# A change to a kernel

A Trainium2 kernel in Tile. Each change is traced through the code before it is run; then its result is given, and at the end why.

## The inputs

From the reference program:

~~~python
D_MODEL = 2048
BATCH = 1
SEQ = 512
DEPTH = 1
N_HEADS = 16
QK_NOPE_DIM = 128
QK_ROPE_DIM = 64
QK_HEAD_DIM = QK_NOPE_DIM + QK_ROPE_DIM
V_HEAD_DIM = 128
Q_LORA_RANK = 512
KV_LORA_RANK = 512
ROPE_THETA = 10000.0
Q_BLOCK = 128
POOL_WINDOWS = (2, 4, 8, 16)
POOL_GROUPS = 4
POOL_GROUP_DIM = D_MODEL // 8
POOL_WIDTH = POOL_GROUPS * POOL_GROUP_DIM
N_BRANCHES = 2
D_FF = (8 * D_MODEL + 3 * 256 - 1) // (3 * 256) * 256
EPS = 1e-6
IN_SPLITS = (Q_LORA_RANK, KV_LORA_RANK, QK_ROPE_DIM, POOL_WIDTH, N_BRANCHES * D_MODEL)
D_IN = sum(IN_SPLITS)
kernel_name = "hybrid_pool_mla_gated_block"
_drawn_inputs = setup_inputs
def setup_inputs(seed: int = 0) -> dict:
    key = jax.random.key(seed)
    ks = jax.random.split(key, 24)
    def w(k, shape, fan_in):
        return jax.random.normal(k, shape, jnp.float32) * fan_in ** -0.5
    def gain(k, shape):
        return 1.0 + 0.02 * jax.random.normal(k, shape, jnp.float32)
    L = DEPTH
    return {
        "x": jax.random.normal(ks[0], (BATCH, SEQ, D_MODEL), jnp.float32),
        "positions": jnp.broadcast_to(jnp.arange(SEQ, dtype=jnp.int32), (BATCH, SEQ)),
        "attn_norm_g": gain(ks[1], (L, D_MODEL)),
        "w_in": w(ks[2], (L, D_MODEL, D_IN), D_MODEL),
        "b_gate": 0.02 * jax.random.normal(ks[3], (L, N_BRANCHES * D_MODEL), jnp.float32),
        "q_a_norm_g": gain(ks[4], (L, Q_LORA_RANK)),
        "w_q_b": w(ks[5], (L, Q_LORA_RANK, N_HEADS * QK_HEAD_DIM), Q_LORA_RANK),
        "kv_a_norm_g": gain(ks[6], (L, KV_LORA_RANK)),
        "w_kv_b": w(ks[7], (L, KV_LORA_RANK, N_HEADS * (QK_NOPE_DIM + V_HEAD_DIM)), KV_LORA_RANK),
        "q_norm_g": gain(ks[8], (L, QK_HEAD_DIM)),
        "k_norm_g": gain(ks[9], (L, QK_HEAD_DIM)),
        "w_attn_o": w(ks[10], (L, N_HEADS * V_HEAD_DIM, D_MODEL), N_HEADS * V_HEAD_DIM),
        "w_pool_grp": w(ks[11], (L, POOL_GROUPS, POOL_GROUP_DIM, POOL_GROUP_DIM), POOL_GROUP_DIM),
        "pool_scale": gain(ks[12], (L, POOL_GROUPS, POOL_GROUP_DIM)),
        "w_pool_o": w(ks[13], (L, POOL_WIDTH, D_MODEL), POOL_WIDTH),
        "w_out": w(ks[14], (L, D_MODEL, D_MODEL), D_MODEL),
        "ffn_norm_g": gain(ks[15], (L, D_MODEL)),
        "w_ffn_gate": w(ks[16], (L, D_MODEL, D_FF), D_MODEL),
        "w_ffn_up": w(ks[17], (L, D_MODEL, D_FF), D_MODEL),
        "w_ffn_down": w(ks[18], (L, D_FF, D_MODEL), D_FF),
    }
def setup_inputs(seed=0):
    import zlib
    import numpy as np
    out = dict(_drawn_inputs(seed))
    spreads = {}
    factors = {'attn_norm_g': 5.137,
     'b_gate': 8.0,
     'q_a_norm_g': 23.265,
     'kv_a_norm_g': 23.655,
     'q_norm_g': 21.419,
     'k_norm_g': 22.076,
     'pool_scale': 16.274,
     'ffn_norm_g': 14.948}
    for name, (base, spread) in spreads.items():
        noise = np.random.default_rng([zlib.crc32(name.encode()), seed]).standard_normal(out[name].shape)
        drawn = base * np.exp(spread * noise) if base else spread * noise
        out[name] = __import__('jax').numpy.asarray(drawn.astype(out[name].dtype))
    for name, factor in factors.items():
        out[name] = (out[name] * factor).astype(out[name].dtype)
    return out
~~~

## The kernel

This version passes the check below. Parts that the changes do not touch are left out, as marked.

~~~python
import math
from contextlib import ExitStack
import concourse.bass as bass
import concourse.tile as tile
from concourse import mybir
from concourse._compat import with_exitstack
F32 = mybir.dt.float32
F32R = mybir.dt.float32r
I32 = mybir.dt.int32
AF = mybir.ActivationFunctionType
ALU = mybir.AluOpType
AX = mybir.AxisListType
S = 512
NT = S // 128
D = 2048
KT = D // 128
NH = 16
NPAIR = NH // 2
# ... lines 19 to 25 left out
V_G1, V_GQA, V_GKVA, V_BG, V_PS, V_G2, V_GQ, V_GK = 0, 16, 20, 24, 56, 64, 80, 81
N_VEC = 82
RAW_BUFS, WSP_BUFS = 3, 5
WS_BUFS = 5
# ... lines 30 to 32 left out
    def __init__(self, ap, n, piece):
        self.ap, self.n = ap, n
        self.pieces = [Piece(self, o, piece) for o in range(0, n, piece)]
class Piece:
    def __init__(self, unit, off, n):
        self.unit, self.off, self.n = unit, off, n
        self.first, self.last = None, -1
        self.beside = False
# ... lines 41 to 45 left out
    def __init__(self, run, i):
        self.run, self.first, self.last, self.unit = run, i, -1, None
class Program:
    def __init__(self):
        self.items, self.pieces, self.before, self.after = [], [], {}, {}
    def item(self, run, pieces=(), post=(), pre=()):
# ... lines 52 to 65 left out
    def emit(self, load, split, start):
        units = list(dict.fromkeys(p.unit for p in self.pieces if p.unit))
        place = {u: n for n, u in enumerate(units)}
        nu = npc = cur = 0
        def load_next():
            nonlocal nu
            load(units[nu])
            nu += 1
        start(load_next)
        for i, run in enumerate(self.items):
# ... lines 76 to 87 left out
            run()
            for f in self.after.get(i, ()):
                f()
        for i in sorted(k for k in self.after if k >= len(self.items)):
# ... lines 92 to 98 stand in the diff
    ctx.enter_context(tc.manual_schedule(engines={mybir.EngineType.PE}))
    const = ctx.enter_context(tc.tile_pool(name="const", bufs=1))
    slots = ctx.enter_context(tc.tile_pool(name="slots", bufs=36))
# ... lines 102 to 107 stand in the diff
    BANKS = {"a": 2, "b": 2, "c": 3, "d": 1}
    def slot(dt=F32, name="s"):
        return slots.tile([128, 2, 512], dt, name=name, tag="s")
    def ps(tag):
        return psum.tile([128, 512], F32, name="ps" + tag, tag=tag, bufs=BANKS[tag])
    def tmp(w=512):
        return work.tile([128, 528], F32, name="tmp", tag="tmp", bufs=6)[:, :w]
    def pair_tile():
        return work.tile([128, 256], F32, name="pt", tag="pt", bufs=2)
    def rope_tile():
        return work.tile([128, NT, 128], F32, name="rt", tag="rt", bufs=2)
    ntag = [0]
    def small(shape, bufs=1, tag=None):
# ... lines 121 to 124 left out
    def split(hi, lo, src, scale=None):
# ... lines 126 to 133 left out
        u.raw = stage.tile([128, 1024], F32, name="raw", tag="raw", bufs=RAW_BUFS)
# ... lines 135 to 137 left out
        p.t = stage.tile([128, 2, 512], F32R, name="wsp", tag="wsp", bufs=WSP_BUFS)
        raw = p.unit.raw[:, p.off:p.off + p.n]
# ... lines 140 to 144 left out
    def mm3(o, w_h, w_l, a_h, a_l, start, stop, onto=False):
        for w, a, first, last in ((w_h, a_h, start, False), (w_h, a_l, False, False), (w_l, a_h, False, stop)):
            pe.matmul(o, w, a, start=first, stop=last, skip_group_check=onto)
    prog = Program()
    def gemm(units, rhs, tags, post, pre=(), hooks=None, nm=4, last=False, ahead=None, tail=None):
        acc = []
# ... lines 151 to 170 left out
        lead = pre(nk - 1) if callable(pre) else ()
# ... lines 172 to 177 left out
    def column(units, rhs, tag, post, pre=()):
        acc = []
# ... lines 180 to 196 left out
    def units_of(w, g, n):
        return [w[g, u] for u in range(n)]
# ... lines 199 to 210 left out
    def vcol(i):
        return vecs[:, i:i + 1]
    def rsqrt(o, in_):
        pool.tensor_tensor(out=o, in0=in_, in1=mhalf[:, :o.free_size()], op=ALU.pow)
    def token_sums(o, acc, tag):
        box = []
        def run():
            box.append(ps(tag))
            for t in range(NT):
                pe.matmul(box[0][:, 2 * t:2 * t + 2], acc[:, t * 128:(t + 1) * 128], ones[:, 0:2],
                          start=True, stop=True)
        def post():
            dve.tensor_copy(o, box[0][:, 0:2 * NT].rearrange("p (t two) -> p t two", two=2)[:, :, 0])
        return run, post
    def token_bc(o, v, tag, make=None):
        dg = [None]
        def prepare():
            dg[0] = make() if make else tmp()
            for t in range(NT):
                dve.tensor_scalar(out=dg[0][:, t * 128:(t + 1) * 128], in0=ident, scalar1=v[:, t:t + 1],
                                  scalar2=None, op0=ALU.mult)
        def run():
            p = ps(tag)
            pe.matmul(p, ones, dg[0], start=True, stop=True)
            dve.tensor_copy(o, p)
        return prepare, run
    def mean_square(s, n):
        dve.tensor_scalar(out=s, in0=s, scalar1=1.0 / n, scalar2=EPS, op0=ALU.mult, op1=ALU.add)
    def square_sum(acc, src, first):
        if first:
            act.activation(out=acc, in_=src, func=AF.Square)
        else:
# ... lines 243 to 248 stand in the diff
    xk = {}
    def load_x(k):
        if k % 2 == 0:
            pair = slot(F32, "xk")
            xk[k], xk[k + 1] = pair[:, 0, :], pair[:, 1, :]
        nc.sync.dma_start(xk[k], xT[k])
    def make_h(k):
        if k and k + 3 < KT:
            load_x(k + 3)
        h = slot(F32R, "hT")
        split(h[:, 0, :], h[:, 1, :], xk[k], vcol(V_G1 + k))
        hT.append(h)
# ... lines 261 to 271 stand in the diff
    inv_bc = small([128, 512], tag="bc")
    s_q, s_kv = small([128, NT]), small([128, NT])
    def x_factor():
        run, post = token_sums(t4, xacc, "b")
# ... lines 276 to 282 left out
    def low_rank_factor(s, ssq, tag):
        run, post = token_sums(s, ssq, tag)
# ... lines 285 to 292 left out
    def start(load_next):
        act.copy(out=mhalf[:, 0:1], in_=mhalf[:, 0:1])
        pw = ps("b")
        for _ in range(WARM):
# ... lines 297 to 304 left out
        for d, s_ in ((ident, ident_d), (cnt, cnt_d), (mask, mask_d), (posi, pos), (freq, freq_d), (rg, rgain)):
            nc.sync.dma_start(d, s_)
    gemm([wcq[0, 0][:, 0:1], wcq[0, 0][:, 1:2]] + units_of(wcq, 0, 8)[1:], h_of, SETS[0],
# ... lines 308 to 315 stand in the diff
    def kr_post(acc):
        krT[0] = slot()[:, 0, :]
        act.copy(out=krT[0], in_=acc)
    def kr_transpose():
# ... lines 320 to 322 left out
        for t in range(NT):
            act.activation(out=kr0[:, t, :], in_=p[:, t * 128:t * 128 + 64], func=AF.Copy, scale=invx[:, t:t + 1])
            dve.scalar_tensor_tensor(out=kr0[:, t, :], in0=p[:, t * 128 + 64:(t + 1) * 128], scalar=invx[:, t:t + 1],
# ... lines 326 to 332 stand in the diff
                return
            us = []
            for a in acc:
                u = tmp(528)
# ... lines 337 to 339 left out
            for m, u in enumerate(us):
# ... lines 341 to 354 left out
                s2 = slot(F32R, "pl")
                split(s2[:, 0, :], s2[:, 1, :], pl)
                pooled[2 * g + j] = s2
        return post
    def group_product(g, tags):
# ... lines 360 to 366 stand in the diff
    for p in kr_pieces:
        p.beside = True
    def kr_step(j):
        def run():
# ... lines 371 to 373 left out
            for b in range(8):
                k = 8 * j + b
                w = kr_pieces[j].t[:, b // 4, b % 4 * 128:(b % 4 + 1) * 128]
                if k:
                    pe.matmul(o[0:64], w[:, 0:64], h_of(k)[:, 1, :], start=False, stop=False)
                pe.matmul(o, w, h_of(k)[:, 0, :], start=k == 0, stop=k == KT - 1)
                if not k:
                    pe.matmul(o[0:64], w[:, 0:64], h_of(k)[:, 1, :], start=False, stop=False)
# ... lines 382 to 395 stand in the diff
    def gate_post(half, j):
        def post(acc, m):
            g = tmp()
            dve.tensor_tensor(out=g, in0=acc[m], in1=inv_bc, op=ALU.mult)
# ... lines 400 to 408 stand in the diff
        def rt():
            idx[0] += 1
            return regs[idx[0] % len(regs)].rearrange("p (t d) -> p t d", d=32)
        def ts(in0, s1, op0, s2=None, op1=None):
# ... lines 413 to 439 left out
        rest = ang
# ... lines 441 to 459 left out
        fs = tt(fa, fb, ALU.add)
        qs = rnd(fs, 0.25)
        fs = tt(fs, qs, ALU.subtract)
# ... lines 463 to 501 left out
    junk = []
# ... lines 503 to 536 left out
        def run():
            box.append(ps("a"))
            for k in range(4):
                mm3(box[0][:, 0:384], cq[k][:, 0, tok], cq[k][:, 1, tok], P.wq[k].h(slice(0, 384)),
                    P.wq[k].l(slice(0, 384)), k == 0, k == 3)
# ... lines 542 to 558 left out
        def run():
            box.append(ps("c"))
            for j in range(2):
                pe.transpose(box[0][:, j * 128:(j + 1) * 128], src[t][:, j * 128:(j + 1) * 128], ident)
# ... lines 563 to 571 left out
        def run():
            box.append(ps("c"))
            src = P.kr if c else P.qr
            for t in range(NT):
                pe.transpose(box[0][:, t * 128:(t + 1) * 128], src[:, t, :], ident)
# ... lines 577 to 625 left out
        def post():
            if t == 0:
                P.vh, P.vl = (slot(F32R, n).rearrange("p a (b d) -> p (a b) d", d=256) for n in ("Vh", "Vl"))
            split(P.vh[:, t, :], P.vl[:, t, :], box[0][:, 0:256], s_kv[:, t:t + 1])
# ... lines 630 to 663 left out
        def run():
            box.append(ps("c"))
            for j in range(i + 1):
                pe.transpose(box[0][:, j * 128:(j + 1) * 128], P.st[h, i][:, j * 128:(j + 1) * 128], ident)
# ... lines 668 to 675 left out
    def pv_item(P, h):
        dc = slice(h * 128, (h + 1) * 128)
        box = []
        def run():
            box.append(ps("a"))
            for j in range(NT):
                c = slice(j * 128, 512)
                mm3(box[0][:, c], P.vh[:, j, dc], P.vl[:, j, dc], P.PT[0][j // 2][:, j % 2, c],
                    P.PT[1][j // 2][:, j % 2, c], j == 0, j == NT - 1)
        def post():
            o = tmp()
            act.copy(out=o, in_=box[0])
# ... lines 688 to 694 stand in the diff
        def fetch(m=m, pg=pg):
            pg.append(tmp())
            nc.sync.dma_start(pg[0], G_d[0][m])
        def post(acc, m=m, pg=pg):
# ... lines 699 to 705 stand in the diff
        head_items.append([lambda t=t: q_item(P0, t)])
        if t:
            head_items[-1].append(lambda t=t: tr_item(P0, t - 1, P0.tq, 0))
    head_items.append([lambda: tr_item(P0, 3, P0.tq, 0), lambda: k_item(P0, 0), lambda: rope_item(P0, 0)])
    for t in range(1, 4):
        head_items.append([lambda t=t: k_item(P0, t)])
    head_items.append([lambda: tr_item(P0, 0, P0.tk, 1), lambda: v_item(P0, 0)])
    for t in range(1, 4):
        head_items.append([lambda t=t: tr_item(P0, t, P0.tk, 1), lambda t=t: v_item(P0, t)])
    def run_all(fs):
# ... lines 716 to 732 stand in the diff
    def fill_step():
        if nfill[0] < len(fill):
# ... lines 735 to 779 left out
        s2 = slot(F32R, "aT")
# ... lines 781 to 783 left out
    for j in range(4):
# ... lines 785 to 790 left out
        def post(acc, m, j=j, pgs=pgs):
# ... lines 792 to 794 left out
            s2 = slot(F32R, "mixT")
# ... lines 796 to 802 left out
                r.append((4, fetch))
            return r
# ... lines 805 to 983 stand in the diff
        x2 = {}
        tiles = (2 * j, 2 * j + 1, HK + 2 * j, HK + 2 * j + 1)
# ... lines 986 to 992 left out
        def post(acc, m, j=j, x2=x2, tiles=tiles, later=later):
# ... lines 994 to 1014 left out
        def hook(steps, n):
            def run():
                for f in steps[:n]:
                    f()
                del steps[:n]
            return lambda: prog.item(run)
        hooks = {}
        if j:
            hooks = {k: hook(before, 2) for k in (range(2, 14, 2) if j < 3 else range(4, 9))}
        if j == 3:
            hooks[9] = lambda: prog.item(lambda: macros[0].load("11"))
            hooks[10] = lambda: prog.item(lambda: [macros[0].load("s1"), macros[0].prepare(1)])
            hooks[11] = lambda: prog.item(lambda: macros[0].prepare(5))
        before = later
# ... lines 1029 to 1055 stand in the diff
            o = os[j]
            o.t, o.b = slot(F32, "t"), slot(F32, "b")
            for a in range(2):
# ... lines 1059 to 1061 left out
        for j, o in enumerate(os):
            w = o.steps()
            if j < 3:
# ... lines 1065 to 1102 stand in the diff
    pi = Fraction(314159265358979323846264338327950288419716939937510582097494459, 10 ** 62)
    f = Fraction(2) ** k / (2 * pi)
    f -= round(f)
# ... lines 1106 to 1108 left out
def kernel(x, positions, attn_norm_g, w_in, b_gate, q_a_norm_g, w_q_b, kv_a_norm_g, w_kv_b,
# ... lines 1110 to 1114 left out
    def tiled(w, n=512):
        k, m = w.shape
        return np.ascontiguousarray(w.reshape(k // 256, 2, 128, m // n, n).transpose(3, 0, 2, 1, 4))
    def columns(w):
        k, m = w.shape
        return np.ascontiguousarray(w.reshape(k // 1024, 8, 128, m // 128, 128).transpose(3, 0, 2, 1, 4))
    x, positions, w_in = np.asarray(x), np.asarray(positions), np.asarray(w_in)[0]
    ins = {}
    ins["xT"] = np.ascontiguousarray(x[0].T).reshape(KT, 128, 512)
    ins["pos"] = np.ascontiguousarray(positions[0].reshape(NT, 128).T)
    ins["wcq"] = tiled(w_in[:, 0:512])
# ... lines 1126 to 1133 stand in the diff
    wkv = np.asarray(w_kv_b)[0].reshape(4, 128, NPAIR, 2, 2, 128)
    ins["wkv"] = np.ascontiguousarray(wkv.transpose(2, 4, 1, 0, 3, 5).reshape(NPAIR, 2, 128, 4, 256))
    ins["wao"] = tiled(np.asarray(w_attn_o)[0])
    order = [t for j in range(4) for t in (2 * j, 2 * j + 1, 8 + 2 * j, 9 + 2 * j)]
    ins["wo"] = tiled(np.ascontiguousarray(np.asarray(w_out)[0].reshape(D, KT, 128)[:, order]).reshape(D, D))
# ... lines 1139 to 1141 left out
    ins["wdp"] = np.stack([tiled(w[:768]) for w in wd])
# ... lines 1143 to 1164 left out
~~~

## The check

Each version is built for the chip and then run in the instruction-level simulator with its race detector on. The run must end, and the outputs must be finite and agree with the reference within bounds. A version can fail by a data race, a semaphore race, a deadlock, NaN or inf, wrong values, a read of memory that it has not written, or a refusal by the build. The simulator fills memory that was never written with NaN and refuses most reads of bytes that still belong to an earlier tile. Tile gives a tile its slot at its first write; tiles of one tag take their slots in the order in which the code first writes them, while other ready work may be reordered; a deadlock over slots is found when the kernel is built.

## Change 1, to the kernel above

~~~diff
--- before.py
+++ after.py
@@ -92,7 +92,7 @@
             for f in self.after[i]:
                 f()
 @with_exitstack
-def hybrid_block(ctx, tc, xT, pos, wcq, wckv, wkr, wu, wgp, wga, wgrp, wpo, wq, wkv, wao, wo,
+def hybrid_block(ctx, tc, xT, pos, wcq, wckv, wkr, wu, wgp0, wgp, wga, wga3, wgrp, wpo, wq, wkv, wao, wo,
                  wg, wup, wdp, wds, vec, rgain, ident_d, mask_d, freq_d, cnt_d, out):
     nc = tc.nc
     act, dve, pool, pe = nc.scalar, nc.vector, nc.gpsimd, nc.tensor
@@ -102,6 +102,8 @@
     dram = ctx.enter_context(tc.tile_pool(name="dram", bufs=1, space=bass.MemoryType.DRAM))
     psum = ctx.enter_context(tc.tile_pool(name="psum", bufs=2, space=bass.MemoryType.PSUM))
     phase = ExitStack()
+    keep_ctx = ExitStack()
+    keep = keep_ctx.enter_context(tc.tile_pool(name="keep", bufs=1))
     stage = phase.enter_context(tc.tile_pool(name="stage", bufs=1))
     work = phase.enter_context(tc.tile_pool(name="work", bufs=1))
     SETS = ("aacc", "bbcd")
@@ -243,6 +245,238 @@
             sq = tmp()
             act.activation(out=sq, in_=src, func=AF.Square)
             dve.tensor_tensor(out=acc, in0=acc, in1=sq, op=ALU.add)
+    HK = KT // 2
+    LO, HI = slice(0, 256), slice(256, 512)
+    class Run:
+        def __init__(self):
+            self.loads, self.steps, self.extra = [], [], {}
+        def macro(self, m):
+            n = len(self.loads)
+            self.loads.extend((m, x) for x in LOADS)
+            for i in m.order:
+                self.steps.append((m, i, n + NEED[i]))
+        def plain(self, m):
+            for u in range(m.nu):
+                self.loads.append((m, u))
+                self.steps.append((m, u, len(self.loads)))
+        def spread(self, first, count, work):
+            for n, f in enumerate(work):
+                self.extra.setdefault(first + n * count // len(work), []).append(f)
+        def load_to(self, n):
+            while self.nload < min(len(self.loads), n):
+                m, x = self.loads[self.nload]
+                m.load(x)
+                self.nload += 1
+        def emit(self, lead, nload=0, nprep=0):
+            self.nload = nload
+            for n, (m, i, _) in enumerate(self.steps):
+                while nprep < min(len(self.steps), n + min(lead, n + 1) + 1):
+                    mm, ii, need = self.steps[nprep]
+                    self.load_to(need + 3)
+                    mm.prepare(ii)
+                    nprep += 1
+                m.product(i)
+                late, deferred[:] = deferred[:], []
+                m.post(i)
+                for f in self.extra.get(n, []) + late:
+                    f()
+            for f in deferred:
+                f()
+            deferred.clear()
+    T = {}
+    class Operands:
+        def __init__(self, key, j, top, bot, temp, skip=()):
+            self.skip = skip
+            self.T, self.j, self.t, self.b, self.temp = T.setdefault(key, {}), j, top, bot, temp
+        def difference(self):
+            self.d = self.temp("d")
+            dve.tensor_tensor(out=self.d[:, :, LO], in0=self.t[:, :, HI], in1=self.t[:, :, LO], op=ALU.subtract)
+        def sums(self):
+            t, b, d = self.t, self.b, self.d
+            dve.tensor_tensor(out=d[:, :, HI], in0=b[:, :, HI], in1=d[:, :, LO], op=ALU.subtract)
+            dve.tensor_tensor(out=d[:, :, LO], in0=t[:, :, HI], in1=b[:, :, HI], op=ALU.subtract)
+            dve.tensor_tensor(out=b[:, :, LO], in0=b[:, :, LO], in1=d[:, :, HI], op=ALU.subtract)
+        def part(self, i):
+            x, c = {1: (self.t, LO), 5: (self.d, LO), 2: (self.b, LO),
+                    6: (self.d, HI), 7: (self.d, LO), 3: (self.b, HI), 4: (self.b, LO)}[i]
+            r = slot(F32R, "T")
+            split(r[:, :, LO], r[:, :, HI], x[:, :, c])
+            self.T[i, self.j] = r
+        def steps(self):
+            return [self.difference] + [lambda i=i: self.part(i) for i in (1, 5, 2) if i not in self.skip] + [self.sums] + \
+                [lambda i=i: self.part(i) for i in (6, 7, 3, 4) if i not in self.skip]
+    def slot_temp(name):
+        return slot(F32, name)
+    ORDER, FIRST = (1, 5, 6, 2, 7, 3, 4), (1, 5, 2, 6, 7, 3, 4)
+    LOADS = ("11", "s1", "12", "s3", "22")
+    NEED = {1: 1, 5: 2, 6: 2, 2: 3, 7: 4, 3: 4, 4: 5}
+    depth, nraw = [WS_BUFS], [0]
+    def raw_tile():
+        nraw[0] += 1
+        if depth[0] < WS_BUFS and nraw[0] % 7 >= 4:
+            return fast[0].tile([128, 1024], F32, name="raw", tag="raw", bufs=3)
+        return slot(F32, "raw").rearrange("p a n -> p (a n)")
+    acts = {}
+    def load_acts(dst, f):
+        pool.dma_start(dst, F_d[f])
+    def load_act(f):
+        r = acts[f] = slot(F32R, "ff")
+        load_acts(r[:, 1, :].bitcast(F32), f)
+    def split_act(f):
+        r = acts[f]
+        split(r[:, 0, :], r[:, 1, :], r[:, 1, :].bitcast(F32))
+    deferred = []
+    class Macro:
+        def __init__(self, key, blocks, first=False, early=()):
+            self.key, self.blocks, self.early = key, blocks, early
+            self.order = FIRST if first else ORDER
+            self.raw, self.s, self.ps = {}, {}, {}
+        def load(self, name):
+            r = raw_tile()
+            def part(b, a):
+                return self.blocks(b, a).rearrange("p a n -> p (a n)")
+            first, second = {"s1": ((2, 1), (2, 2)), "s3": ((1, 1), (2, 1))}.get(name) or ((int(name[0]), int(name[1])), None)
+            nc.sync.dma_start(r, part(*first))
+            if second:
+                pool.dma_start(r, part(*second), accum_op=ALU.add)
+            self.raw[name] = r
+        def prepare(self, i):
+            raw = self.raw
+            if i == 6:
+                dve.tensor_tensor(out=raw["11"], in0=raw["s1"], in1=raw["11"], op=ALU.add)
+            elif i == 3:
+                dve.tensor_tensor(out=raw["12"], in0=raw["12"], in1=raw["11"], op=ALU.add)
+            src = raw[{1: "11", 6: "11", 2: "12", 7: "s3", 5: "s1", 4: "22", 3: "12"}[i]]
+            self.s[i] = split_unit(src, i in self.early)
+        def operand(self, i, k):
+            return T[self.key][i, k // 2][:, k % 2, :].rearrange("p (a n) -> p a n", a=2)
+        def product(self, i):
+            first = i in (1, 5)
+            if first:
+                self.ps[i] = ps("a" if i == 1 else "d")
+            o = self.ps[{2: 1, 7: 6, 4: 6}.get(i, i)]
+            h, l = self.s[i]
+            t = [self.operand(i, k) for k in range(HK)]
+            for k in range(HK):
+                pe.matmul(o.rearrange("p (a n) -> p a n", a=2), h[:, k * 128:(k + 1) * 128], t[k],
+                          start=k == 0 and first, stop=False, skip_group_check=not first)
+            for k in range(HK):
+                pe.matmul(o[:, LO], l[:, k * 128:(k + 1) * 128], t[k][:, 0, :], start=False, stop=k == HK - 1,
+                          skip_group_check=not first)
+        def fold(self, o, bank):
+            u = fast[0].tile([128, 256], F32, name="u", tag="u", bufs=2)
+            act.copy(out=u, in_=bank[:, HI])
+            dve.tensor_tensor(out=o, in0=bank[:, LO], in1=u, op=ALU.add)
+        def post(self, i):
+            if i == 1:
+                self.ps[6] = ps("b")
+                act.activation(out=self.ps[6], in_=self.ps[1], func=AF.Copy, scale=-1.0)
+            elif i == 5:
+                self.p5 = fast[0].tile([128, 512], F32, name="p5", tag="p5", bufs=1)
+                act.copy(out=self.p5, in_=self.ps[5])
+            elif i == 6:
+                self.ps[3] = ps("c")
+                act.activation(out=self.ps[3], in_=self.ps[6], func=AF.Copy, scale=-1.0)
+            elif i == 2:
+                self.gu = fast[0].tile([128, 2, 512], F32, name="gu", tag="gu", bufs=2)
+                self.fold(self.gu[:, 0, LO], self.ps[1])
+            elif i == 7:
+                self.w = wide("w")
+                dve.tensor_tensor(out=self.w[:, 1, :], in0=self.ps[6], in1=self.p5, op=ALU.add)
+            elif i == 3:
+                w = self.w
+                dve.tensor_tensor(out=w[:, 0, :], in0=self.ps[3], in1=self.p5, op=ALU.subtract)
+                dve.tensor_tensor(out=self.gu[:, :, HI], in0=w[:, :, LO], in1=w[:, :, HI], op=ALU.add)
+            else:
+                self.fold(self.gu[:, 1, LO], self.ps[6])
+            self.done(i, self.gu if i in (2, 3, 4) else None)
+    fast = [None]
+    def wide(name):
+        return fast[0].tile([128, 2, 512], F32, name=name, tag="w", bufs=1)
+    def split_unit(src, early=False):
+        if early:
+            h, l = (slot(F32R, "ws0").rearrange("p a n -> p (a n)") for _ in range(2))
+        else:
+            r = fast[0].tile([128, 2, 1024], F32R, name="ws", tag="ws", bufs=depth[0])
+            h, l = r[:, 0, :], r[:, 1, :]
+        split(h, l, src)
+        return h, l
+    class Gates(Macro):
+        def __init__(self, half, w, m, m0):
+            super().__init__("h", lambda b, a: w[m + b - 1, a - 1])
+            self.half, self.m, self.m0 = half, m, m + m0
+        def operand(self, i, k):
+            if i <= 3:
+                return hT[k + (HK if i > 1 else 0)][:, :, HI if i == 3 else LO]
+            return super().operand(i, k)
+        def done(self, i, g):
+            for a in {3: (0,), 4: (1,)}.get(i, ()):
+                m = self.m0 + a
+                dve.tensor_tensor(out=g[:, a, :], in0=g[:, a, :], in1=inv_bc, op=ALU.mult)
+                def last(a=a, m=m):
+                    act.activation(out=g[:, a, :], in_=g[:, a, :], func=AF.Sigmoid, bias=vcol(V_BG + 16 * self.half + m))
+                    nc.sync.dma_start(G_d[self.half][m], g[:, a, :])
+                deferred.append(last)
+    class GateUp(Macro):
+        def __init__(self, f):
+            super().__init__("x", lambda b, a: (wg, wup)[b - 1][f, a - 1], f == 0, (1, 5) if f == 0 else ())
+            self.f = f
+        def done(self, i, g):
+            if i == 3:
+                dve.tensor_tensor(out=g[:, 0, :], in0=g[:, 0, :], in1=inv2_bc, op=ALU.mult)
+            elif i == 4:
+                act.activation(out=g[:, 0, :], in_=g[:, 0, :], func=AF.Silu)
+                def last():
+                    dve.tensor_tensor(out=g[:, 1, :], in0=g[:, 0, :], in1=g[:, 1, :], op=ALU.mult)
+                    nc.sync.dma_start(F_d[self.f], g[:, 1, :])
+                deferred.append(last)
+    class Down(Macro):
+        def __init__(self, key, w, j, last):
+            super().__init__(key, lambda b, a: w[2 * j + b - 1, a - 1], j == 0)
+            self.j, self.last = j, last
+        def done(self, i, g):
+            if i == 1 and self.last:
+                self.x = slot(F32, "xr")
+                nc.sync.dma_start(self.x, X2_d[2 * self.j:2 * self.j + 2].rearrange("a p n -> p a n"))
+            for a, c in {2: ((0, LO),), 3: ((0, HI), (1, HI)), 4: ((1, LO),)}.get(i, ()):
+                dve.tensor_tensor(out=g[:, a, c], in0=g[:, a, c], in1=inv2_bc[:, c], op=ALU.mult)
+                if self.last:
+                    dve.tensor_tensor(out=g[:, a, c], in0=g[:, a, c], in1=self.x[:, a, c], op=ALU.add)
+            k = 2 * self.j
+            if i == 4 and not self.last:
+                deferred.append(lambda: pool.dma_start(X2_d[k:k + 2].rearrange("a p n -> p a n"), g, accum_op=ALU.add))
+            elif i == 4:
+                nc.sync.dma_start(out[k + 1], g[:, 1, :])
+            elif i == 3 and self.last:
+                nc.sync.dma_start(out[k], g[:, 0, :])
+    class Plain:
+        def __init__(self, w, j, f0, nu, tags):
+            self.w, self.j, self.f0, self.nu, self.tags = w, j, f0, nu, tags
+            self.raw, self.s, self.acc = {}, {}, []
+        def load(self, u):
+            r = raw_tile()
+            nc.sync.dma_start(r, self.w[self.j, u].rearrange("p a n -> p (a n)"))
+            self.raw[u] = r
+        def prepare(self, u):
+            self.s[u] = split_unit(self.raw[u])
+        def product(self, u):
+            if not u:
+                self.acc = [ps(t) for t in self.tags]
+            h, l = self.s[u]
+            for k in (2 * u, 2 * u + 1):
+                a = acts[self.f0 + k]
+                for m in range(4):
+                    c = slice((k % 2) * 512 + m * 128, (k % 2) * 512 + (m + 1) * 128)
+                    mm3(self.acc[m], h[:, c], l[:, c], a[:, 0, :], a[:, 1, :], k == 0, k == 2 * self.nu - 1)
+        def post(self, u):
+            if u < self.nu - 1:
+                return
+            for a in range(2):
+                o = fast[0].tile([128, 2, 512], F32, name="gu", tag="gu", bufs=2)
+                for b in range(2):
+                    dve.tensor_tensor(out=o[:, b, :], in0=self.acc[2 * a + b], in1=inv2_bc, op=ALU.mult)
+                k = 4 * self.j + 2 * a
+                deferred.append(lambda o=o, k=k: pool.dma_start(X2_d[k:k + 2].rearrange("a p n -> p a n"), o, accum_op=ALU.add))
     hT = []
     xacc, lrsq = slot(), slot()
     xacc = xacc[:, 0, :]
@@ -261,11 +495,22 @@
     def h_of(k):
         return hT[k]
     cq, ckv = [], []
+    LR_d = dram.tile([16, 128, 2, 512], F32, name="LR_d")
+    nspill = [0]
+    def spill(parts, c):
+        pool.dma_start(LR_d[nspill[0]], c.bitcast(F32))
+        parts.append(nspill[0])
+        nspill[0] += 1
+    def fetch_back(parts):
+        for i, n in enumerate(parts):
+            c = slot(F32R, "lr")
+            pool.dma_start(c.bitcast(F32), LR_d[n])
+            parts[i] = c
     def low_rank_post(parts, ssq, gcol):
         def post(acc, m):
             c = slot(F32R, "lr")
             split(c[:, 0, :], c[:, 1, :], acc[m], vcol(gcol + m))
-            parts.append(c)
+            spill(parts, c)
             square_sum(ssq, acc[m], m == 0)
         return post
     invx, invx2, t4 = small([128, NT]), small([128, NT]), small([128, NT])
@@ -308,8 +553,6 @@
          low_rank_post(cq, lrsq[:, 0, :], V_GQA), ahead=make_h,
          hooks={k: (lambda k=k: prog.item(lambda: square_sum(xacc, xk[k - 1], k == 1))) for k in range(1, KT - 1)})
     prog.item(lambda: [square_sum(xacc, xk[k], False) for k in (KT - 2, KT - 1)])
-    gemm(units_of(wckv, 0, 8), h_of, SETS[1], low_rank_post(ckv, lrsq[:, 1, :], V_GKVA),
-         hooks={5: lambda: prog.item(lambda: rope_tables())})
     kr0 = slot()[:, 0, 0:256].rearrange("p (t d) -> p t d", d=64)
     kss = small([128, NT])
     krT = [None]
@@ -326,7 +569,7 @@
                                      in1=kr0[:, t, :], op0=ALU.mult, op1=ALU.add)
             sq = tmp(64)
             act.activation(out=sq, in_=kr0[:, t, :], func=AF.Square, accum_out=kss[:, t:t + 1])
-    pooled, z = {}, {}
+    pooled, zs = {}, []
     def pool_post(g2):
         def post(acc, m):
             if m < 3:
@@ -360,7 +603,7 @@
         def post(acc, m):
             s2 = slot(F32R, "z")
             split(s2[:, 0, :], s2[:, 1, :], acc[m], vcol(V_PS + 2 * g + m))
-            z[2 * g + m] = s2
+            spill(zs, s2)
         gemm([wgrp[g]], lambda k: pooled[2 * g + k], tags, post, nm=2)
     kr_acc = []
     kr_pieces = Unit(wkr, 1024, 512).pieces
@@ -382,14 +625,34 @@
         return run
     for j in range(2):
         prog.item(kr_step(j), [kr_pieces[j]], [(0, lambda: kr_post(kr_acc[0]))] if j else ())
+    xops = [None] * 4
+    def x_fetch(j):
+        o = xops[j] = Operands("h", j, slot(F32, "t"), slot(F32, "b"), slot_temp, (1, 2, 3))
+        for a in range(2):
+            nc.sync.dma_start(o.t[:, a, :], xT[2 * j + a])
+            nc.sync.dma_start(o.b[:, a, :], xT[HK + 2 * j + a])
+    def x_scale(j):
+        o = xops[j]
+        for r, k0 in ((o.t, 2 * j), (o.b, HK + 2 * j)):
+            for a in range(2):
+                dve.tensor_scalar(out=r[:, a, :], in0=r[:, a, :], scalar1=vcol(V_G1 + k0 + a), scalar2=None, op0=ALU.mult)
+    def x_work(j):
+        fs = [lambda: x_fetch(j), lambda: x_scale(j)]
+        fs += [lambda n=n: xops[j].steps()[n]() for n in range(6)]
+        return fs
+    def spaced(fs, at):
+        return {k: (lambda f=f: prog.item(f)) for k, f in zip(at, fs)}
     gemm(units_of(wu, 0, 8), h_of, SETS[0], pool_post(0), hooks={
         1: x_factor,
         3: lambda: low_rank_factor(s_q, lrsq[:, 0, :], "b"),
-        4: lambda: low_rank_factor(s_kv, lrsq[:, 1, :], "b"),
         5: lambda: prog.item(bc_prepare),
         7: lambda: prog.item(bc_run),
+        8: lambda: prog.item(lambda: rope_tables()),
         9: lambda: prog.item(kr_transpose)})
-    gemm(units_of(wu, 1, 8), h_of, SETS[1], pool_post(1))
+    gemm(units_of(wu, 1, 8), h_of, SETS[1], pool_post(1), hooks=spaced(x_work(0), (1, 4, 6, 8, 10, 12, 13, 14)))
+    groups = {6: lambda: group_product(0, "bb"), 8: lambda: group_product(1, "bb"), 11: lambda: group_product(2, "bb"),
+              14: lambda: group_product(3, "bb")}
+    gemm(units_of(wckv, 0, 8), h_of, SETS[0], low_rank_post(ckv, lrsq[:, 1, :], V_GKVA), hooks=groups)
     G_d = [dram.tile([KT, 128, 512], F32, name=f"G{i}_d") for i in range(2)]
     P_d = dram.tile([KT, 128, 512], F32, name="P_d")
     A_d = dram.tile([KT, 128, 512], F32, name="A_d")
@@ -400,9 +663,9 @@
             act.activation(out=g, in_=g, func=AF.Sigmoid, bias=vcol(V_BG + 16 * half + 4 * j + m))
             nc.sync.dma_start(G_d[half][4 * j + m], g)
         return post
-    tabq, tabk_ = work.tile([128, NT, 128], F32, name="tabq", tag="tabq", bufs=1), []
+    tabq, tabk_ = keep.tile([128, NT, 128], F32, name="tabq", tag="tabq", bufs=1), []
     posf = small([128, NT])
-    kr = work.tile([128, NT, 64], F32, name="kr", tag="kr", bufs=1)
+    kr = keep.tile([128, NT, 64], F32, name="kr", tag="kr", bufs=1)
     def rope_registers():
         regs = [sl[:, a, c * 128:(c + 1) * 128] for sl in (slot() for _ in range(4)) for a in range(2) for c in range(4)]
         idx = [0]
@@ -688,7 +951,7 @@
             nc.sync.dma_start(A_d[2 * P.p + h], o)
         prog.item(run, (), [(0, post)])
     def z_of(k):
-        return z[k]
+        return zs[k]
     fill = []
     for m in range(KT):
         pg = []
@@ -699,7 +962,41 @@
             dve.tensor_tensor(out=pg[0], in0=acc, in1=pg[0], op=ALU.mult)
             nc.sync.dma_start(P_d[m], pg[0])
         fill += column([wpo[m]], z_of, "d", post, [(0, fetch)])
-    gates = [(half, j) for half in range(2) for j in range(4)]
+    plan = {k: [] for k in range(15)}
+    for k, f in zip((0, 1, 2, 2, 3, 3, 4, 4), x_work(1)):
+        plan[k].append(f)
+    for k, f in zip((4, 6, 7, 7, 8, 8, 9, 9), x_work(2)):
+        plan[k].append(f)
+    for k, f in zip((9, 11, 12, 12, 13, 13, 14, 14), x_work(3)):
+        plan[k].append(f)
+    hooks = {k: (lambda fs=fs: prog.item(lambda: [f() for f in fs])) for k, fs in plan.items() if fs}
+    def with_factor(f):
+        def run():
+            low_rank_factor(s_kv, lrsq[:, 1, :], "a")
+            f()
+        return run
+    hooks[1] = with_factor(hooks[1])
+    hooks[5] = lambda: prog.item(norm_terms)
+    gemm(units_of(wgp0, 0, 8), h_of, SETS[1], gate_post(0, 0), hooks=hooks)
+    prog.emit(load_unit, split_piece, start)
+    phase.close()
+    phase = ExitStack()
+    depth[0] = 3
+    fast[0] = phase.enter_context(tc.tile_pool(name="fastg", bufs=1, reuse_waits="tile"))
+    E = mybir.EngineType
+    phase.enter_context(tc.manual_schedule(engines={E.PE, E.Activation, E.DVE}))
+    run = Run()
+    for half, w, m0, n in ((0, wgp, 4, 12), (1, wga, 0, 12)):
+        for m in range(0, n, 2):
+            run.macro(Gates(half, w, m, m0))
+    run.emit(2)
+    phase.close()
+    phase = ExitStack()
+    stage = phase.enter_context(tc.tile_pool(name="stage1", bufs=1, reuse_waits="tile"))
+    work = phase.enter_context(tc.tile_pool(name="work1", bufs=1, reuse_waits="tile"))
+    depth[0] = WS_BUFS
+    prog = Program()
+    junk[:] = []
     P0 = Pair(0)
     head_items = []
     for t in range(4):
@@ -716,17 +1013,14 @@
         for f in fs:
             f()
     head_items[-1].append(lambda: rope_item(P0, 1))
-    for n, (half, j) in enumerate(gates):
-        hooks = {}
-        if n == 0:
-            hooks = {6: lambda: group_product(0, "bb"),
-                     8: lambda: group_product(1, "bb"), 11: lambda: group_product(2, "bb"),
-                     14: lambda: group_product(3, "bb")}
-        if n == 2:
-            hooks = {4: lambda: prog.item(norm_terms)}
-        if n == len(gates) - 1:
-            hooks = {3 + i: (lambda fs=fs: run_all(fs)) for i, fs in enumerate(head_items)}
-        gemm(units_of((wgp, wga)[half], j, 8), h_of, SETS[n % 2], gate_post(half, j), hooks=hooks)
+    def restart(load_next):
+        load_next()
+        load_next()
+        junk.append(tmp())
+        for parts in (cq, ckv, zs):
+            fetch_back(parts)
+    gemm(units_of(wga3, 0, 8), h_of, SETS[1], gate_post(1, 3),
+         hooks={3 + i: (lambda fs=fs: run_all(fs)) for i, fs in enumerate(head_items)})
     ROUND = ("V1 S00 S02 q0 S01 T00 q1 S03 rq0 rq1 q2 q3 S10 rq2 T02 T01 f k0 T03 rq3 S11 k1 "
              "S12 rk0 V0 rk1 k2 Rq S13 T10 T11 k3 v0 T12 f T13 v1 rk2 v2 Rk f rk3 f v3").split()
     nfill = [0]
@@ -805,179 +1099,7 @@
         gemm(units_of(wao, j, 8), lambda k: aT[k], SETS[j % 2], post, pre=pre)
     X2_d = dram.tile([KT, 128, 512], F32, name="X2_d")
     F_d = dram.tile([FT, 128, 512], F32, name="F_d")
-    HK = KT // 2
-    LO, HI = slice(0, 256), slice(256, 512)
     xacc2 = [None]
-    T = {}
-    class Operands:
-        def __init__(self, key, j, top, bot, temp):
-            self.T, self.j, self.t, self.b, self.temp = T.setdefault(key, {}), j, top, bot, temp
-        def difference(self):
-            self.d = self.temp("d")
-            dve.tensor_tensor(out=self.d[:, :, LO], in0=self.t[:, :, HI], in1=self.t[:, :, LO], op=ALU.subtract)
-        def sums(self):
-            t, b, d = self.t, self.b, self.d
-            dve.tensor_tensor(out=d[:, :, HI], in0=b[:, :, HI], in1=d[:, :, LO], op=ALU.subtract)
-            dve.tensor_tensor(out=d[:, :, LO], in0=t[:, :, HI], in1=b[:, :, HI], op=ALU.subtract)
-            dve.tensor_tensor(out=b[:, :, LO], in0=b[:, :, LO], in1=d[:, :, HI], op=ALU.subtract)
-        def part(self, i):
-            x, c = {1: (self.t, LO), 5: (self.d, LO), 2: (self.b, LO),
-                    6: (self.d, HI), 7: (self.d, LO), 3: (self.b, HI), 4: (self.b, LO)}[i]
-            r = slot(F32R, "T")
-            split(r[:, :, LO], r[:, :, HI], x[:, :, c])
-            self.T[i, self.j] = r
-        def steps(self):
-            return [self.difference] + [lambda i=i: self.part(i) for i in (1, 5, 2)] + [self.sums] + \
-                [lambda i=i: self.part(i) for i in (6, 7, 3, 4)]
-    def slot_temp(name):
-        return slot(F32, name)
-    ORDER, FIRST = (1, 5, 6, 2, 7, 3, 4), (1, 5, 2, 6, 7, 3, 4)
-    LOADS = ("11", "s1", "12", "s3", "22")
-    NEED = {1: 1, 5: 2, 6: 2, 2: 3, 7: 4, 3: 4, 4: 5}
-    LEAD = 3
-    acts = {}
-    def load_acts(dst, f):
-        pool.dma_start(dst, F_d[f])
-    def load_act(f):
-        r = acts[f] = slot(F32R, "ff")
-        load_acts(r[:, 1, :].bitcast(F32), f)
-    def split_act(f):
-        r = acts[f]
-        split(r[:, 0, :], r[:, 1, :], r[:, 1, :].bitcast(F32))
-    deferred = []
-    class Macro:
-        def __init__(self, key, blocks, first=False, early=()):
-            self.key, self.blocks, self.early = key, blocks, early
-            self.order = FIRST if first else ORDER
-            self.raw, self.s, self.ps = {}, {}, {}
-        def load(self, name):
-            r = slot(F32, "raw").rearrange("p a n -> p (a n)")
-            def part(b, a):
-                return self.blocks(b, a).rearrange("p a n -> p (a n)")
-            first, second = {"s1": ((2, 1), (2, 2)), "s3": ((1, 1), (2, 1))}.get(name) or ((int(name[0]), int(name[1])), None)
-            nc.sync.dma_start(r, part(*first))
-            if second:
-                pool.dma_start(r, part(*second), accum_op=ALU.add)
-            self.raw[name] = r
-        def prepare(self, i):
-            raw = self.raw
-            if i == 6:
-                dve.tensor_tensor(out=raw["11"], in0=raw["s1"], in1=raw["11"], op=ALU.add)
-            elif i == 3:
-                dve.tensor_tensor(out=raw["12"], in0=raw["12"], in1=raw["11"], op=ALU.add)
-            src = raw[{1: "11", 6: "11", 2: "12", 7: "s3", 5: "s1", 4: "22", 3: "12"}[i]]
-            self.s[i] = split_unit(src, i in self.early)
-        def product(self, i):
-            first = i in (1, 5)
-            if first:
-                self.ps[i] = ps("a" if i == 1 else "d")
-            o = self.ps[{2: 1, 7: 6, 4: 6}.get(i, i)]
-            h, l = self.s[i]
-            t = [T[self.key][i, k // 2][:, k % 2, :] for k in range(HK)]
-            for k in range(HK):
-                pe.matmul(o, h[:, k * 128:(k + 1) * 128], t[k], start=k == 0 and first, stop=False,
-                          skip_group_check=not first)
-            for k in range(HK):
-                pe.matmul(o[:, LO], l[:, k * 128:(k + 1) * 128], t[k][:, LO], start=False, stop=k == HK - 1,
-                          skip_group_check=not first)
-        def fold(self, o, bank):
-            u = fast[0].tile([128, 256], F32, name="u", tag="u", bufs=2)
-            act.copy(out=u, in_=bank[:, HI])
-            dve.tensor_tensor(out=o, in0=bank[:, LO], in1=u, op=ALU.add)
-        def post(self, i):
-            if i == 1:
-                self.ps[6] = ps("b")
-                act.activation(out=self.ps[6], in_=self.ps[1], func=AF.Copy, scale=-1.0)
-            elif i == 5:
-                self.p5 = fast[0].tile([128, 512], F32, name="p5", tag="p5", bufs=1)
-                act.copy(out=self.p5, in_=self.ps[5])
-            elif i == 6:
-                self.ps[3] = ps("c")
-                act.activation(out=self.ps[3], in_=self.ps[6], func=AF.Copy, scale=-1.0)
-            elif i == 2:
-                self.gu = fast[0].tile([128, 2, 512], F32, name="gu", tag="gu", bufs=2)
-                self.fold(self.gu[:, 0, LO], self.ps[1])
-            elif i == 7:
-                self.w = wide("w")
-                dve.tensor_tensor(out=self.w[:, 1, :], in0=self.ps[6], in1=self.p5, op=ALU.add)
-            elif i == 3:
-                w = self.w
-                dve.tensor_tensor(out=w[:, 0, :], in0=self.ps[3], in1=self.p5, op=ALU.subtract)
-                dve.tensor_tensor(out=self.gu[:, :, HI], in0=w[:, :, LO], in1=w[:, :, HI], op=ALU.add)
-            else:
-                self.fold(self.gu[:, 1, LO], self.ps[6])
-            self.done(i, self.gu if i in (2, 3, 4) else None)
-    fast = [None]
-    def wide(name):
-        return fast[0].tile([128, 2, 512], F32, name=name, tag="w", bufs=1)
-    def split_unit(src, early=False):
-        if early:
-            h, l = (slot(F32R, "ws0").rearrange("p a n -> p (a n)") for _ in range(2))
-        else:
-            r = fast[0].tile([128, 2, 1024], F32R, name="ws", tag="ws", bufs=WS_BUFS)
-            h, l = r[:, 0, :], r[:, 1, :]
-        split(h, l, src)
-        return h, l
-    class GateUp(Macro):
-        def __init__(self, f):
-            super().__init__("x", lambda b, a: (wg, wup)[b - 1][f, a - 1], f == 0, (1, 5) if f == 0 else ())
-            self.f = f
-        def done(self, i, g):
-            if i == 3:
-                dve.tensor_tensor(out=g[:, 0, :], in0=g[:, 0, :], in1=inv2_bc, op=ALU.mult)
-            elif i == 4:
-                act.activation(out=g[:, 0, :], in_=g[:, 0, :], func=AF.Silu)
-                def last():
-                    dve.tensor_tensor(out=g[:, 1, :], in0=g[:, 0, :], in1=g[:, 1, :], op=ALU.mult)
-                    nc.sync.dma_start(F_d[self.f], g[:, 1, :])
-                deferred.append(last)
-    class Down(Macro):
-        def __init__(self, key, w, j, last):
-            super().__init__(key, lambda b, a: w[2 * j + b - 1, a - 1], j == 0)
-            self.j, self.last = j, last
-        def done(self, i, g):
-            if i == 1 and self.last:
-                self.x = slot(F32, "xr")
-                nc.sync.dma_start(self.x, X2_d[2 * self.j:2 * self.j + 2].rearrange("a p n -> p a n"))
-            for a, c in {2: ((0, LO),), 3: ((0, HI), (1, HI)), 4: ((1, LO),)}.get(i, ()):
-                dve.tensor_tensor(out=g[:, a, c], in0=g[:, a, c], in1=inv2_bc[:, c], op=ALU.mult)
-                if self.last:
-                    dve.tensor_tensor(out=g[:, a, c], in0=g[:, a, c], in1=self.x[:, a, c], op=ALU.add)
-            k = 2 * self.j
-            if i == 4 and not self.last:
-                deferred.append(lambda: pool.dma_start(X2_d[k:k + 2].rearrange("a p n -> p a n"), g, accum_op=ALU.add))
-            elif i == 4:
-                nc.sync.dma_start(out[k + 1], g[:, 1, :])
-            elif i == 3 and self.last:
-                nc.sync.dma_start(out[k], g[:, 0, :])
-    class Plain:
-        def __init__(self, w, j, f0, nu, tags):
-            self.w, self.j, self.f0, self.nu, self.tags = w, j, f0, nu, tags
-            self.raw, self.s, self.acc = {}, {}, []
-        def load(self, u):
-            r = slot(F32, "raw").rearrange("p a n -> p (a n)")
-            nc.sync.dma_start(r, self.w[self.j, u].rearrange("p a n -> p (a n)"))
-            self.raw[u] = r
-        def prepare(self, u):
-            self.s[u] = split_unit(self.raw[u])
-        def product(self, u):
-            if not u:
-                self.acc = [ps(t) for t in self.tags]
-            h, l = self.s[u]
-            for k in (2 * u, 2 * u + 1):
-                a = acts[self.f0 + k]
-                for m in range(4):
-                    c = slice((k % 2) * 512 + m * 128, (k % 2) * 512 + (m + 1) * 128)
-                    mm3(self.acc[m], h[:, c], l[:, c], a[:, 0, :], a[:, 1, :], k == 0, k == 2 * self.nu - 1)
-        def post(self, u):
-            if u < self.nu - 1:
-                return
-            for a in range(2):
-                o = fast[0].tile([128, 2, 512], F32, name="gu", tag="gu", bufs=2)
-                for b in range(2):
-                    dve.tensor_tensor(out=o[:, b, :], in0=self.acc[2 * a + b], in1=inv2_bc, op=ALU.mult)
-                k = 4 * self.j + 2 * a
-                deferred.append(lambda o=o, k=k: pool.dma_start(X2_d[k:k + 2].rearrange("a p n -> p a n"), o, accum_op=ALU.add))
     macros = [GateUp(f) for f in range(FT)]
     rest = []
     for j in range(4):
@@ -1029,27 +1151,14 @@
         gemm(units_of(wo, j, 8), lambda k: mixT[k], SETS[j % 2], post, pre=[(0, fetch)], hooks=hooks, last=j == 3, tail=4 if j == 3 else None)
     inv2_bc = small([128, 512], tag="bc")
     inv2, t42 = small([128, NT]), small([128, NT])
-    prog.emit(load_unit, split_piece, start)
+    prog.emit(load_unit, split_piece, restart)
     phase.close()
+    keep_ctx.close()
     phase = ExitStack()
     fast[0] = phase.enter_context(tc.tile_pool(name="fast", bufs=1, reuse_waits="tile"))
-    E = mybir.EngineType
     phase.enter_context(tc.manual_schedule(engines={E.PE, E.Activation, E.DVE}))
     sums_run, sums_post = token_sums(t42, xacc2[0], "a")
     bc2_prepare, bc2_run = token_bc(inv2_bc, inv2, "a", lambda: fast[0].tile([128, 512], F32, name="dg", tag="gu", bufs=2))
-    loads, steps, extra = [], [], {}
-    def add_macro(m):
-        n = len(loads)
-        loads.extend((m, x) for x in LOADS)
-        for i in m.order:
-            steps.append((m, i, n + NEED[i]))
-    def add_plain(m):
-        for u in range(m.nu):
-            loads.append((m, u))
-            steps.append((m, u, len(loads)))
-    def spread(first, count, work):
-        for n, f in enumerate(work):
-            extra.setdefault(first + n * count // len(work), []).append(f)
     def operand_work(key, f0):
         os = [Operands(key, j, None, None, wide) for j in range(4)]
         def fetch(j):
@@ -1065,38 +1174,24 @@
                 w.insert(5, lambda j=j: fetch(j + 1))
             r += w
         return [lambda: fetch(0)], r
+    run = Run()
     for m in macros:
-        add_macro(m)
-    extra.update({0: [rest[0]], 1: rest[1:], 2: [sums_run, sums_post, lambda: mean_square(t42, D), lambda: rsqrt(inv2, t42)],
+        run.macro(m)
+    run.extra.update({0: [rest[0]], 1: rest[1:], 2: [sums_run, sums_post, lambda: mean_square(t42, D), lambda: rsqrt(inv2, t42)],
                   3: [bc2_prepare], 4: [bc2_run]})
     for c in range(2):
         f0 = HT * c
-        n = len(steps)
-        spread(n - 6, 2, [lambda f=f: load_act(f) for f in range(f0, f0 + 6)])
-        spread(n - 3, 4, [lambda f=f: split_act(f) for f in range(f0, f0 + 6)])
+        n = len(run.steps)
+        run.spread(n - 6, 2, [lambda f=f: load_act(f) for f in range(f0, f0 + 6)])
+        run.spread(n - 3, 4, [lambda f=f: split_act(f) for f in range(f0, f0 + 6)])
         for j in range(4):
-            add_plain(Plain(wdp[c], j, f0, 3, SETS[j % 2]))
+            run.plain(Plain(wdp[c], j, f0, 3, SETS[j % 2]))
         ahead, work = operand_work(c, f0 + 6)
-        spread(n - 1, 1, ahead)
-        spread(n + 1, 11, work)
+        run.spread(n - 1, 1, ahead)
+        run.spread(n + 1, 11, work)
         for j in range(8):
-            add_macro(Down(c, wds[c], j, c == 1))
-    nload, nprep = 2, 2
-    for n, (m, i, _) in enumerate(steps):
-        while nprep < min(len(steps), n + LEAD + 1):
-            mm, ii, need = steps[nprep]
-            while nload < min(len(loads), need + 3):
-                loads[nload][0].load(loads[nload][1])
-                nload += 1
-            mm.prepare(ii)
-            nprep += 1
-        m.product(i)
-        late, deferred[:] = deferred[:], []
-        m.post(i)
-        for f in extra.get(n, []) + late:
-            f()
-    for f in deferred:
-        f()
+            run.macro(Down(c, wds[c], j, c == 1))
+    run.emit(3, 2, 2)
     phase.close()
 def _turns(k):
     from fractions import Fraction
@@ -1126,8 +1221,10 @@
     ins["wckv"] = tiled(w_in[:, 512:1024])
     ins["wkr"] = np.ascontiguousarray(w_in[:, 1024:1088].reshape(KT, 128, 64).transpose(1, 0, 2))
     ins["wu"] = tiled(w_in[:, 1088:2112])
-    ins["wgp"] = tiled(w_in[:, 2112:4160])
-    ins["wga"] = tiled(w_in[:, 4160:6208])
+    ins["wgp0"] = tiled(w_in[:, 2112:2624])
+    ins["wgp"] = columns(w_in[:, 2624:4160])
+    ins["wga"] = columns(w_in[:, 4160:5696])
+    ins["wga3"] = tiled(w_in[:, 5696:6208])
     ins["wgrp"] = np.ascontiguousarray(np.asarray(w_pool_grp)[0].reshape(4, 2, 128, 256).transpose(0, 2, 1, 3))
     ins["wpo"] = columns(np.asarray(w_pool_o)[0])[:, 0]
     ins["wq"] = tiled(np.asarray(w_q_b)[0], 384)
~~~

### Trace

1. The diff in order.
 - Signature: adds `wgp0`, `wga3`. New pool `keep`, held by `keep_ctx`.
 - `Run`, `Operands` (with `skip`), `Macro` and `Plain` move up. `Macro.product` uses 3-D views. `raw_tile`, `depth` and `Gates` are new.
 - `low_rank_post` and the group product spill to `LR_d`, 16 entries; `fetch_back` returns them.
 - The ckv gemm moves behind wu. `x_work` builds `T["h"]`. `tabq` and `kr` move to `keep`.
 - One tiled gate gemm, a pool phase `fastg` with 12 macros, then a second `Program` with `restart`.
 - FFN loop becomes `run.emit(3, 2, 2)`. The host arrays are re-sliced.

2. Host slices. `wgp0` is columns 2112:2624, `wgp` 2624:4160, `wga` 4160:5696, `wga3` 5696:6208. The widths are 512, 1536, 1536, 512. `columns` gives shape [12, 2, 128, 8, 128], so `w[m + b - 1, a - 1]` with m = 0, 2, ..., 10 reaches index 11 at most. `self.m = m + m0` is 4..15 for half 0 and 0..11 for half 1. `gate_post(0, 0)` and `gate_post(1, 3)` give the rest. Each G_d tile has one writer.

3. Does `LR_d` overflow or mix? cq spills 4 (n = 0..3); ckv and the groups share the counter for 4 + 8 more, last n = 15. Each list keeps its own numbers. Groups run 0, 1, 2, 3 with m = 0, 1, so `zs[2g+m]` holds the former `z[2g+m]`. `LR_d` is a Tile DRAM tile, so read-after-write gets semaphores. The rebuilt tile has shape [128, 2, 512] in both directions, 4 bytes per element, without a cast.

4. Are `cq`, `ckv`, `zs` replaced before they are read? `restart` runs at the head of the second `emit`; q items read `cq[k]` inside `run`, and `z_of` formerly read a dictionary filled during emission, so it is called late. Integers are gone by then. The DMA writes F32 bytes that were already rounded F32R. Whether a builder check objects to the bitcast is not something the Trainium skill says.

5. Operands. `skip` is (1, 2, 3), so `steps()` has difference, part 5, sums, parts 6, 7, 4: six entries, matching `range(6)`. With fetch and scale there are eight, matching each zip of eight. The plan for j = 1: 0 fetch, 1 scale, 2 difference and part 5, 3 sums and part 6, 4 parts 7 and 4. Key 5 is in no zip, so `hooks[5]` overwrites nothing. j = 3 ends at 14.

6. Operand identity. Part 1 is top LO, part 2 bottom LO before sums, part 3 bottom HI. `Gates.operand` returns `hT[k]`, `hT[k+8]` with LO, and `hT[k+8]` with HI. That is the same x times g1. Shape [128, 2, 256], plane 0 high and plane 1 low. The T branch rearranges 512 columns into the same shape. The output view has 512 columns in one bank, and `t[k][:, 0, :]` has 256 against `o[:, LO]`. Legal.

7. Slots in the gate phase. hT holds 16 and T["h"] 4 x 4 = 16, so 4 of 36 remain. Can the raws exceed that? Before prepare(7), `load_to(need + 3)` leaves 11, 12, s3, 22, next 11 and next s1: six, since s1 died at prepare(6). These lie within seven consecutive loads. `nraw[0] % 7 >= 4` sends three of each seven to the fast raw tag (bufs=3) and four to slots. Before prepare(4) next 12 enters, but 11 and 12 died at prepare(3), so the span stays within seven. Exactly four slots suffice. The x temporaries are finished; `kr0`'s last printed use precedes this phase, its later readers being in left-out lines near `norm_terms`, which runs at hook 5 of gp0.

8. Slots earlier. wu1: hT 16, pooled 8, T 4, x temporaries 3, xacc/lrsq/kr slots about 4, total 35 as an upper count. At part 4 of x_work(3): 16 + 16 + b = 33. It fits. On restart: 16 hT plus 16 fetched = 32, the same occupancy as cq, ckv, z and hT in the former last gate gemm.

9. Prepared weights. `run.emit(2)`: n = 0 prepares 2; n = 1 reaches 4; n = 10 reaches 13, so 10, 11, 12 live, three `ws` tiles against `depth[0] = 3`. The FFN call with lead 3: n = 0 prepares none beyond the two given, n = 1 reaches 4, n = 2 reaches 6; four live against 5. `nload` 2 matches the hooks that load "11" and "s1", and `depth[0]` is back to 5 there.

10. PSUM. gp0 uses "bbcd" and its factor uses "a" (two banks, neither held). ckv uses "aacc" with groups on "bb". wu0 uses "aacc" with factors on "b". No request exceeds a tag's banks. Seeds: `post(1)` writes a "b" bank with ScalarE and `product(6)` uses start=False. The Trainium skill's PSUM page states that such writes do not set the bits, so a prior matmul must have. Both "b" banks were written over 512 columns by gp0's two simultaneous accumulators. This holds on "b" after the narrow `token_sums` of wu0, because gp0 comes after them. For "c", wu1 takes one, ckv two and gp0 one after wu0, all 512 columns wide; rotation covers three banks. Which bank `kr_transpose` uses is left out.

11. Gate epilogue. At i = 3, gu[:, :, HI] and gu[0, LO] are complete, so a = 0 is scaled; at i = 4, a = 1. `last` binds a and m as defaults and g by call, runs one step later, and then stores. gu has two buffers; the next macro's gu is written at its product 2, after the stores were issued.

12. Space. fastg: raw 12, ws 24, u 2, p5 2, gu 8, w 4 = 52 KiB, with keep 3 KiB makes 55. The FFN pool has 40 + 2 + 2 + 8 + 4 = 56 KiB without keep and fits in the passing code. `keep` outlives both `phase.close()` calls and closes after the second emission, so `tabq` and `kr` stay valid. `stage1` and `work1` have the old tags.

13. Rebinding `prog`, `stage`, `work`: nested functions read the enclosing names when called, so later items land in the new `Program`. `junk[:] = []` drops the tile of the closed pool, and `restart` supplies another.

14. Weighing. The riskiest new accesses are the slot-tight raws, closed by the seven-load window of step 7, and the ScalarE-seeded banks, closed for "b" by gp0's full-width writes. Left-out lines (`norm_terms`, tabk storage, kr's bank) keep some doubt about deadlock or seeds. No printed line leads to a failure; a pass is forecast.

Verdict before the run: it passes the check (chance of passing: 73 in 100).

### Result

The version passed the check. It also gave the right result on a Trainium2 chip.

## Why change 1 passed

A near version deadlocked:

~~~text
DeadlockException: Deadlock detected!
Tile wsp_1914 (needed by I-1915, InstTensorCopy from kernel.py::129) is waiting for a slot of tag 'wsp' (without tag= or offset=, a tile's tag is its name) of pool 'stage' (bufs=5); all of that tag's slots are held by wsp_1781, wsp_1800, wsp_1815, wsp_1858, wsp_1883.
Tile psd_1888 (needed by I-1889, InstMatmult from kernel.py::222) is waiting for a slot of tag 'd' of pool 'psum' (bufs=1); all of that tag's slots are held by psd_1870.
[cut]
~~~

From that version to this one:

~~~diff
--- before.py
+++ after.py
@@ -973,5 +973,5 @@
     def with_factor(f):
         def run():
-            low_rank_factor(s_kv, lrsq[:, 1, :], "d")
+            low_rank_factor(s_kv, lrsq[:, 1, :], "a")
             f()
         return run
@@ -1020,5 +1020,5 @@
         for parts in (cq, ckv, zs):
             fetch_back(parts)
-    gemm(units_of(wga3, 0, 8), h_of, SETS[0], gate_post(1, 3),
+    gemm(units_of(wga3, 0, 8), h_of, SETS[1], gate_post(1, 3),
          hooks={3 + i: (lambda fs=fs: run_all(fs)) for i, fs in enumerate(head_items)})
     ROUND = ("V1 S00 S02 q0 S01 T00 q1 S03 rq0 rq1 q2 q3 S10 rq2 T02 T01 f k0 T03 rq3 S11 k1 "
~~~

The easiest place to break is the `s_kv` factor that `with_factor` puts at hook 1 of the `gate_post(0, 0)` gemm. That gemm runs on `SETS[1]`, "bbcd", so it takes the only "d" bank (`"d": 1`). `low_rank_factor(s_kv, lrsq[:, 1, :], "a")` asks for a tag outside that set. Its two banks were used by the ckv gemm on "aacc", which comes before.

With "d" in that line the build stopped: `psd_1888`, needed by I-1889, waits while `psd_1870` holds the slot. I-1889 stands at line 222, which is the matmul of `token_sums`, and `psd_1870` is likely the gemm's accumulator. The PE is in `manual_schedule`, so the later products that would free the accumulator stand behind that matmul. The full `wsp` tag is likely the backlog of split pieces.

The second differing line matters alike: the wga3 gemm on `SETS[0]` would hold both "a" banks while its head items run `box.append(ps("a"))` in `q_item`. `SETS[1]` leaves "a" free. The printed message shows no wait on "a", and that line alone was not run.

The deciding rule comes from the code (`BANKS`, `SETS`, the PE's `manual_schedule`) and the message: where the PE's order is fixed by hand, a product placed inside a gemm needs a bank that the gemm does not hold.

The trace in hindsight. The forecast was right. Step 10 decided it: "gp0 uses "bbcd" and its factor uses "a" (two banks, neither held)". It did not test the wga3 gemm against `q_item`'s `ps("a")`, the other place in the near version's diff. Step 2 is false in "`self.m = m + m0` is 4..15": the code sets `self.m` to m and `self.m0` to m + m0, which is 4 to 14 in even steps for half 0; only with `a` added does it reach 15. Step 1 lists `Run` among the classes that move up, but the earlier version has no such class: it is new, made from `add_macro`, `add_plain`, `spread` and the loop over `steps`. The counts of steps 7, 9 and 12 recount as stated. Steps 7 and 10 rested partly on left-out lines (`norm_terms`, the bank of `kr_transpose`). The pass in the simulator and on the chip settles the doubts about the bitcast, deadlock and seeds for this version.

To carry over. When a side product is moved into another gemm, or a gemm's bank set changes, compare every PSUM tag requested by its hooks with the banks its accumulators hold, above all a tag with one bank, on an engine whose order is fixed by hand.
